# A change to a kernel

A Trainium2 kernel in raw Bass for eight cores. Each change is traced through the code before it is run; then its result is given, and at the end why.

## The inputs

From the reference program:

~~~python
D_MODEL = 1024
BATCH = 4
SEQ = 4096
DEPTH = 1
GRID_W = 64
HEAD_DIM = 64
N_NA_HEADS = D_MODEL // 128
NA_WIDTH = N_NA_HEADS * HEAD_DIM
WIN_H = 8
WIN_W = 16
N_FOURIER_GROUPS = 4
FOURIER_WIDTH = D_MODEL // 2
FOURIER_GROUP_DIM = FOURIER_WIDTH // N_FOURIER_GROUPS
IN_WIDTH = 3 * NA_WIDTH + FOURIER_WIDTH + 2 * D_MODEL
D_FF = 4 * D_MODEL
N_MOD = 6
EPS = 1e-6
def setup_inputs(seed: int = 0) -> dict:
    key = jax.random.key(seed)
    ks = jax.random.split(key, 18)
    f32 = jnp.float32
    def nrm(k, shape, fan_in):
        return jax.random.normal(k, shape, f32) * (fan_in ** -0.5)
    L = DEPTH
    return {
        "x": jax.random.normal(ks[0], (BATCH, SEQ, D_MODEL), f32),
        "c": jax.random.normal(ks[1], (BATCH, D_MODEL), f32),
        "norm1_w": 1.0 + 0.05 * jax.random.normal(ks[2], (L, D_MODEL), f32),
        "norm2_w": 1.0 + 0.05 * jax.random.normal(ks[3], (L, D_MODEL), f32),
        "w_ada": nrm(ks[4], (L, D_MODEL, N_MOD * D_MODEL), D_MODEL) * 0.5,
        "b_ada": 0.02 * jax.random.normal(ks[5], (L, N_MOD * D_MODEL), f32),
        "w_in": nrm(ks[6], (L, D_MODEL, IN_WIDTH), D_MODEL),
        "b_in": 0.02 * jax.random.normal(ks[7], (L, IN_WIDTH), f32),
        "q_norm_w": 1.0 + 0.05 * jax.random.normal(ks[8], (L, HEAD_DIM), f32),
        "k_norm_w": 1.0 + 0.05 * jax.random.normal(ks[9], (L, HEAD_DIM), f32),
        "rpb": 0.1 * jax.random.normal(ks[10], (L, N_NA_HEADS, 2 * WIN_H - 1, 2 * WIN_W - 1), f32),
        "w_na_out": nrm(ks[11], (L, NA_WIDTH, D_MODEL), NA_WIDTH),
        "w_fn_out": nrm(ks[12], (L, FOURIER_WIDTH, D_MODEL), FOURIER_WIDTH),
        "b_fn_out": 0.02 * jax.random.normal(ks[13], (L, D_MODEL), f32),
        "w_o": nrm(ks[14], (L, D_MODEL, D_MODEL), D_MODEL),
        "w_mlp_in": nrm(ks[15], (L, D_MODEL, D_FF), D_MODEL),
        "w_mlp_out": nrm(ks[16], (L, D_FF, D_MODEL), D_FF),
    }
~~~

## The kernel

This version passes the check below. Parts that the changes do not touch are left out, as marked.

~~~python
import contextlib
import numpy as np
import ml_dtypes
import concourse.bass as bass
import concourse.mybir as mybir
from concourse.bass_utils import run_bass_kernel_spmd
F32 = mybir.dt.float32
BF16 = mybir.dt.bfloat16
AF = mybir.ActivationFunctionType
ALU = mybir.AluOpType
AX = mybir.AxisListType
EPS = 1e-6
KB = 1024
ARENA_BYTES = 206 * KB
NEG = -30000.0
LAG = 2
BT_PARTS = (((0, 0, 256), (256, 384, 256)), ((0, 128, 128), (128, 384, 384)), ((0, 256, 640),))
BT_HEAD = 896
ZORD = [0, 32] + list(range(1, 32))
def phase_a_steps():
    qkv = [(kind, idx) for idx in range(4) for kind in "qkv"]
    fold = [x for i in range(8) for x in (qkv[i], ("w", i))] + [("b", 0)] + qkv[8:]
    last = ["q0", "k0", "v0", "q1", "k1", "v1", "q2", "k2", "m0", "q3", "k3", "v2", "K0", "K1", "V0", "K2", "K3", "m1",
            "V1", "v3"]
    groups = [["q0", "q1", "q2", "k0", "q3", "k1", "v0", "k2", "v1", "k3", "v2", "v3"],
              [kind + str(idx) for kind, idx in fold], [kind + str(idx) for kind, idx in qkv], last]
    order = [(g, name) for g, names in enumerate(groups) for name in names]
    base = [[g for g, _ in order].index(i) for i in range(4)]
    inject = {}
    def put(i, *what):
        inject.setdefault(i, []).append(what)
    for g, pairs in enumerate([((0, 2), (4, 3)), ((0, 4), (9, 5)), ((0, 6), (4, 7)), ((0, 8), (7, 9), (13, 10))]):
        for at, q in pairs:
            i = base[g] + at
            put(i, "S", 2 * q)
            put(i + 1, "S", 2 * q + 1)
            put(i + 2, "L", q)
            put(i + 3, "D", q)
            if q <= 8:
                put(i + 5, "B", q, 0)
                put(i + 7, "B", q, 1)
    for h in range(8):
        put(base[2] + 3 + 2 * h, "E", h)
    steps = [("B", 0, 0), ("B", 0, 1), ("B", 1, 0), ("B", 1, 1)]
    pend, seen, j = {}, set(), 0
    for p in range(len(order) + LAG):
        steps += inject.get(p, [])
        if p < len(order):
            g, name = order[p]
            o = 4 if name[0] in "KV" else g
            kind, idx = name[0].lower(), int(name[1])
            steps.append(("P", p, kind, idx, o, j if kind in "qk" else -1, o not in seen))
            seen.add(o)
            if kind in "qk":
                pend[p] = j
                j += 1
        if p - LAG in pend:
            steps.append(("Q", pend.pop(p - LAG)))
    return steps
def filler():
    fill = [[] for _ in range(129)]
    fill[0].append(("T", 0, 0))
    fill[1].append(("T", 0, 1))
    for M in range(8):
        b = 2 + 11 * M
        if M < 6:
            fill[b + 1].append(("S", 22 + 2 * M))
            fill[b + 4].append(("S", 23 + 2 * M))
            fill[b + 6].append(("L", 11 + M))
            fill[b + 7].append(("D", 11 + M))
        for t, h, at in ((0, 0, 1), (0, 1, 3), (1, 0, 7), (1, 1, 9)):
            fill[b + at].append(("V", M, t, h, 0))
            fill[b + at + 1].append(("V", M, t, h, 1))
        for t, e, at in ((0, 0, 6), (0, 1, 7), (1, 0, 11), (1, 1, 12)):
            fill[b + at].insert(0, ("X", M, t, e))
        if M < 7:
            fill[b + 5].append(("T", M + 1, 0))
            fill[b + 10].append(("T", M + 1, 1))
    for i in range(6):
        fill[8 + 10 * i].append(("m", 2 + i))
# ... lines 81 to 85 left out
def build_program():
    nc = bass.Bass("TRN2", target_bir_lowering=False)
    def din(name, shape, dt=F32):
        return nc.dram_tensor(name, list(shape), dt, kind="ExternalInput").ap()
# ... lines 90 to 105 left out
    out_d = nc.dram_tensor("out", [2048, 1024], F32, kind="ExternalOutput").ap()
    S_d = nc.dram_tensor("scr_rows", [64, 64, 512], BF16, kind="Internal").ap()
# ... lines 108 to 118 left out
    STEPS = phase_a_steps()
    PROJ = [s for s in STEPS if s[0] == "P"]
    NP = len(PROJ)
    QK = [s for s in PROJ if s[5] >= 0]
    NQ = len(QK)
    KJ = [s[5] for s in QK if s[2] == "k"]
    NK = len(KJ)
    EVP = {s[1]: n + 1 for n, s in enumerate(s for s in PROJ if s[5] < 0)}
    FIRST = {kind: min(s[1] for s in PROJ if s[2] == kind) for kind in "qkvwbm"}
    PM = [s[1] for s in PROJ if s[2] == "m"]
    PWB = max(s[1] for s in PROJ if s[2] in "wb")
    ITEMS = [(lp, h) for lp in range(16) for h in range(8)]
    FILL = filler()
    STEPS16 = [(qt, tb) for qt in range(4) for tb in range(4)]
    BEG, END, EVA, EVD = {}, {}, {}, {}
    def use_ends(key, by_act):
        END[key] = len(END) + 1
        if by_act:
            EVA[key] = len(EVA) + 1
        else:
            EVD[key] = len(EVD) + 1
# ... lines 140 to 152 left out
    AT = {n: key for key, n in BEG.items()}
    es = contextlib.ExitStack()
    with es:
        arena = es.enter_context(nc.sbuf_tensor("arena", [128, ARENA_BYTES // 2], BF16))
        PS_all = es.enter_context(nc.psum_tensor("ps_all", [128, 4096], F32))
        def sem(name):
            return es.enter_context(nc.semaphore(name))
        def V(off, shape, dt):
            n = int(np.prod(shape[1:]))
            esz = 2 if dt == BF16 else 4
            off = int(off)
            assert off % 4 == 0 and off + n * esz <= ARENA_BYTES, (off, shape)
            v = arena[0:shape[0], off // 2:(off + n * esz) // 2]
            if dt == F32:
                v = v.bitcast(F32)
            if len(shape) == 3:
                v = v.rearrange("p (a b) -> p a b", a=shape[1])
            elif len(shape) == 4:
                v = v.rearrange("p (a b c) -> p a b c", a=shape[1], b=shape[2])
            return v
        def bank(k):
            return PS_all[:, k * 512:(k + 1) * 512]
        def pair(k):
            return PS_all[:, k * 1024:(k + 1) * 1024]
        def bank_bf(k):
            return bank(k).bitcast(BF16)
        def bc(ap, shape):
            return ap.to_broadcast(list(shape))
# ... lines 181 to 188 left out
        gs1 = V(2368, [128, 8], F32)
        gs2 = V(2400, [128, 8], F32)
        ppx = V(2432, [128, 32], F32)
        sh1, sh2 = ppx[:, 0:8], ppx[:, 16:24]
# ... lines 193 to 203 left out
        hT_own = V(14 * KB, [128, 8, 2048], BF16)
# ... lines 205 to 229 left out
        XC_OFF = [155 * KB, 155 * KB + 2560, 155 * KB + 5120, 187 * KB, 187 * KB + 2560]
# ... lines 231 to 233 left out
        YT = V(80 * KB, [128, 4, 2048], BF16)
# ... lines 235 to 239 left out
        stga = [V(o * KB, [128, 512], F32) for o in (187, 191)]
        stgb = [V(o * KB, [128, 512], F32) for o in (189, 84)]
        mT = V(96 * KB, [128, 8, 2048], BF16)
        sa = [V((62 + i * 2) * KB, [128, 512], F32) for i in range(2)]
        sbg = [V((66 + i * 2) * KB, [128, 512], F32) for i in range(2)]
        t1 = [V((70 + i * 2) * KB, [128, 512], F32) for i in range(2)]
        t2 = [V((74 + i * 2) * KB, [128, 512], F32) for i in range(2)]
        stgo = [V((155 + i * 4) * KB, [128, 1024], F32) for i in range(2)]
        Wo = V(187 * KB, [128, 8, 1024], BF16)
        acc = [V((131 + 4 * g if g < 8 else 62 + 4 * (g - 8) if g < 12 else 80 + 4 * (g - 12)) * KB, [128, 1024], F32)
               for g in range(16)]
        W1q = [V(46 * KB, [128, 8, 1024], BF16), V(96 * KB, [128, 8, 1024], BF16)]
        W2q = [V(163 * KB, [128, 8, 1024], BF16), V(112 * KB, [128, 8, 1024], BF16)]
        stg2 = [V((179 + i * 4) * KB, [128, 1024], F32) for i in range(2)]
        h2T = V(14 * KB, [128, 8, 2048], BF16)
        xs2 = [V(o * KB, [128, 1024], BF16) for o in (128, 78, 203, 6)]
        junk2 = V(4 * KB, [128, 1024], BF16)
        aTq = [V((187 + i * 8) * KB, [128, 8, 512], BF16) for i in range(2)]
        sqf = [V(o * KB, [128, 512], F32) for o in (128, 203)]
        s_cst, s_sm, s_gbc = sem("cst_in"), sem("smalls_in"), sem("gbc_in")
        s_wa, s_sc, s_rep = [sem(f"wada_in{i}") for i in range(4)], sem("silu"), sem("silu_rep")
        s_mod, s_m1, s_vk, s_ak = sem("mod1_mm"), sem("mod1_ready"), sem("dve_own"), sem("act_own")
        s_win = {k: sem(f"w{k}_in") for k in "qrkvw"}
        s_ss, s_lnx = sem("x_ss"), sem("x_ln")
        s_x, s_rst, s_xs = [sem(f"x_in{i}") for i in range(3)], sem("x_rstd"), sem("xs_ready")
        s_tp, s_tpe = sem("tp_done"), sem("hT_ready")
        s_pj, s_pe_ev = sem("proj_done"), sem("proj_out")
        s_sq, s_bn, s_ln, s_rs, s_qk, s_kw = sem("qk_sq"), sem("qk_sum"), sem("qk_ln"), sem("qk_rstd"), sem("qk_normed"), sem("k_weighted")
        s_twb, s_bt, s_bte, s_wa2, s_m2 = sem("twb_in"), [sem(f"btab_in{i}") for i in range(8)], sem("btab_exp"), sem("wada2_in"), sem("mod2_ready")
        s_S, s_ex, s_P, s_PV = sem("scores"), sem("exp"), sem("probs"), sem("pv")
        s_rec, s_fin = sem("att_rec"), sem("att_norm")
        s_mu, s_mA, s_mD = sem("spare_mm"), sem("spare_act"), sem("spare_dve")
        s_x1w, s_xc, s_zB = [sem("x1_out0"), sem("x1_out1")], [sem(f"xc_in{i}") for i in range(5)], sem("z_lower")
        s_wna, s_wg, s_wf, s_wfn = sem("wna_in"), [sem(f"wg_in{i}") for i in range(4)], [sem("wf_in0"), sem("wf_in1")], sem("wfn_ready")
        s_mg, s_sa, s_sb, s_t1, s_t2, s_m = sem("mg_mm"), sem("sig_a"), sem("sig_b"), sem("mg_t1"), sem("mg_t2"), sem("mT_ready")
        s_so, s_wo = [sem("wo_in0"), sem("wo_in1")], sem("wo_ready")
        s_xr, s_C, s_acc = [sem(f"xr_in{i}") for i in range(4)], sem("wo_mm"), sem("acc_x1")
        s_xs2, s_tp2, s_h2 = sem("xs2_ready"), sem("tp2_done"), sem("h2T_ready")
        s_w1 = [sem("w1_in0"), sem("w1_in1")]
        s_st2, s_w2 = [sem("w2_in0"), sem("w2_in1")], sem("w2_ready")
        s_u, s_sqf, s_a, s_d, s_ac2, s_out = sem("up_mm"), sem("up_sq"), sem("up_act"), sem("down_mm"), sem("acc_add"), sem("out_done")
        def spare_free(e, key):
            n = BEG[key]
            if n >= 2:
                old = AT[n - 2]
                if old in EVA:
                    e.wait_ge(s_mA, EVA[old])
                else:
                    e.wait_ge(s_mD, EVD[old])
        def spare(key):
            return bank(6 + BEG[key] % 2)
        def zcols(k1):
            return Zv[:, k1:k1 + 1] if k1 in (0, 32) else Zv[:, k1:65 - k1:64 - 2 * k1]
        def pe_program(e):
            def mod2(out, i):
                if i in (0, 1, 6, 7):
                    for kc in range(8):
                        ins = e.matmul(out, lhsT=screp[:, kc, :], rhs=wada2[:, kc, :], start=(kc == 0), stop=(kc == 7))
                else:
                    for cb in range(4):
                        for kc in range(8):
                            ins = e.matmul(out[:, cb:cb + 1], lhsT=wada2[:, kc, cb * 128:(cb + 1) * 128],
                                           rhs=scb[:, kc:kc + 1], start=(kc == 0), stop=(kc == 7))
                return ins
            def transposes(q, half):
                b = 2 * q + half
                tp = bank_bf(b if b < 4 else 0)
                e.wait_ge(s_xs, 2 * q + 2)
                if b >= 4:
                    e.wait_ge(s_tpe, b)
                for k in range(4):
                    for t in range(2):
                        kc = 4 * half + k
                        ins = e.transpose(out=tp[:, k * 256 + t * 128:k * 256 + (t + 1) * 128],
                                          in_=xs[(2 * q + t) % 4][:, kc * 128:(kc + 1) * 128], identity=ident)
                ins.then_inc(s_tp)
            e.wait_ge(s_cst, 16)
            for q in range(2):
                for half in range(2):
                    transposes(q, half)
            e.wait_ge(s_rep, 1)
            for nb in range(4):
                e.wait_ge(s_wa[nb], 16)
                for cb in range(4):
                    for kc in range(8):
                        ins = e.matmul(bank(7)[:, nb * 4 + cb:nb * 4 + cb + 1],
                                       lhsT=wada_buf[nb][:, kc, cb * 128:(cb + 1) * 128], rhs=scb[:, kc:kc + 1],
                                       start=(kc == 0), stop=(kc == 7))
            ins.then_inc(s_mod)
            for s in STEPS:
                if s[0] == "B":
                    if s[1] >= 2:
                        transposes(s[1], s[2])
                elif s[0] == "P":
                    _, p, kind, idx, o, j, first = s
                    if first:
                        e.wait_ge(s_tpe, 4 * o + 4 if o < 4 else 18)
                    if p >= 6:
                        old = PROJ[p - 6]
                        if old[5] >= 0:
                            e.wait_ge(s_qk, old[5] + 1)
                        else:
                            e.wait_ge(s_pe_ev, EVP[p - 6])
                    if kind in "qkvw" and p == FIRST[kind]:
                        e.wait_ge(s_win[kind], 16 if kind == "q" else 32)
                    if (kind, idx, o) == ("q", 2, 0):
                        e.wait_ge(s_win["r"], 16)
                    out = bank(1 + p % 6)
                    hts = hT_own[:, :, o * 512:(o + 1) * 512] if o < 4 else hTh
                    n = 512 if o < 4 else 256
                    if kind in "qk":
# ... lines 351 to 377 left out
            def scores(it):
                lp, h = ITEMS[it]
                c1, hp = max(lp + 2, 3), h // 2
                if it >= 2:
                    e.wait_ge(s_ex, it)
                for jj in range(4 if lp < 2 else 5):
                    for t in range(2):
                        pr = slice(64 * t, 64 * t + 64)
                        ins = e.matmul(pair(t)[:, jj * 128:(jj + 1) * 128],
                                       lhsT=kT[pr, hp, (c1 - jj) * 128:(c1 - jj + 1) * 128],
                                       rhs=qT[pr, hp, lp * 128:(lp + 1) * 128], start=True, stop=True)
                ins.then_inc(s_S)
            def att_tp(lp):
                key = ("att", lp)
                e.wait_ge(s_fin, 2 * lp + 2)
                spare_free(e, key)
                tpa = spare(key).bitcast(BF16)
                attf = att[lp % 2].rearrange("p a b -> p (a b)")
                for hp in range(4):
                    ins = e.transpose(out=tpa[:, hp * 128:(hp + 1) * 128], in_=attf[:, hp * 128:(hp + 1) * 128],
                                      identity=ident)
                ins.then_inc(s_mu)
# ... lines 400 to 476 left out
            for it in range(32):
                oc, tb = it // 4, it % 4
                kb = 4 * (it % 2)
                cols = slice(tb * 512, (tb + 1) * 512)
                oA = slice(oc * 128, (oc + 1) * 128)
                oG = slice((oc % 2) * 128, (oc % 2 + 1) * 128)
                if it % 8 == 0:
                    e.wait_ge(s_wg[it // 8], 32)
                if it >= 2:
                    e.wait_ge(s_t2, it - 1)
                for kc in range(8):
                    e.matmul(bank(kb), lhsT=WgA[oc // 2][:, kc, oG], rhs=hT_own[:, kc, cols], start=(kc == 0), stop=(kc == 7))
                for kc in range(8):
                    e.matmul(bank(kb + 1), lhsT=WgB[oc // 2][:, kc, oG], rhs=hT_own[:, kc, cols], start=(kc == 0),
                             stop=(kc == 7))
                for hp in range(4):
                    e.matmul(bank(kb + 2), lhsT=Wna[:, hp, oA], rhs=attT[:, hp, cols], start=(hp == 0),
                             stop=(hp == 3))
                for gq in range(4):
                    ins = e.matmul(bank(kb + 3), lhsT=Wfn[:, gq, oA], rhs=YT[:, gq, cols], start=(gq == 0),
                                   stop=(gq == 3))
                ins.then_inc(s_mg)
            def tp2(q):
                e.wait_ge(s_xs2, 2 * q + 2)
                for half in range(2):
                    b = 2 * q + half
                    if b >= 2:
                        e.wait_ge(s_h2, b - 1)
                    for k in range(4):
                        for t in range(2):
                            kc = 4 * half + k
                            ins = e.transpose(out=bank_bf(4 + half)[:, k * 256 + t * 128:k * 256 + (t + 1) * 128],
                                              in_=xs2[(2 * q + t) % 4][:, kc * 128:(kc + 1) * 128], identity=ident)
                    ins.then_inc(s_tp2)
            e.wait_ge(s_t2, 32)
            e.wait_ge(s_m, 32)
            e.wait_ge(s_wo, 8)
            for g in range(16):
                if g >= 2:
                    e.wait_ge(s_acc, g - 1)
                for half in range(2):
                    hc = slice(half * 512, (half + 1) * 512)
                    for oc in range(8):
                        ins = e.matmul(pair(g % 2)[:, hc], lhsT=mT[:, oc, g * 128:(g + 1) * 128], rhs=Wo[:, oc, hc],
                                       start=(oc == 0), stop=(oc == 7))
                ins.then_inc(s_C)
                if g >= 3 and g % 2 == 1:
                    tp2((g - 3) // 2)
            tp2(7)
            def up(i):
                qt, tb = STEPS16[i]
                if tb == 0:
                    e.wait_ge(s_w1[qt % 2], 128 * (qt // 2 + 1))
                for fc in range(8):
                    n = 8 * i + fc
                    if n >= 4:
                        e.wait_ge(s_a, n - 3)
                    for kc in range(8):
                        ins = e.matmul(bank(n % 4), lhsT=W1q[qt % 2][:, kc, fc * 128:(fc + 1) * 128],
                                       rhs=h2T[:, kc, tb * 512:(tb + 1) * 512], start=(kc == 0), stop=(kc == 7))
                    ins.then_inc(s_u)
            def down(i):
                qt, tb = STEPS16[i]
                if tb == 0:
                    e.wait_ge(s_w2, 8 * (qt + 1))
                e.wait_ge(s_a, 8 * (i + 1))
                for tl in range(4):
                    for half in range(2):
                        n = 8 * i + 2 * tl + half
                        if n >= 4:
                            e.wait_ge(s_ac2, n - 3)
                        hc = slice(half * 512, (half + 1) * 512)
                        for fc in range(8):
                            ins = e.matmul(bank(4 + n % 4), lhsT=aTq[i % 2][:, fc, tl * 128:(tl + 1) * 128],
                                           rhs=W2q[qt % 2][:, fc, hc], start=(fc == 0), stop=(fc == 7))
                        ins.then_inc(s_d)
            e.wait_ge(s_acc, 16)
            e.wait_ge(s_h2, 16)
            up(0)
            for i in range(16):
                if i + 1 < 16:
                    up(i + 1)
                down(i)
        def act_program(e):
            own = 0
            def square(n):
                e.wait_ge(s_x[n % 3], 16 * (n // 3 + 1))
                e.activation(out=junk, in_=xin[n % 3], func=AF.Square, accum_out=stat[:, n:n + 1]).then_inc(s_ss)
            def rnorm(q):
                st = stat[:, 2 * q:2 * q + 2]
                e.wait_ge(s_ss, 2 * q + 2)
                e.activation(out=st, in_=st, func=AF.Ln, scale=1.0, bias=eps1k).then_inc(s_lnx)
                e.wait_ge(s_lnx, q + 1)
                e.activation(out=st, in_=st, func=AF.Exp, scale=-0.5).then_inc(s_rst)
            e.wait_ge(s_sm, 16)
            e.activation(out=sc_sb, in_=c_sb, func=AF.Silu).then_inc(s_sc)
            e.wait_ge(s_vk, 1)
            for q in range(2):
                for n in (2 * q, 2 * q + 1):
                    if n >= 1:
                        e.wait_ge(s_ss, n)
                    square(n)
                rnorm(q)
            for s in STEPS:
                if s[0] == "S":
                    e.wait_ge(s_ss, s[1])
                    square(s[1])
                elif s[0] == "L":
                    rnorm(s[1])
                elif s[0] == "P" and s[5] >= 0:
                    p, j = s[1], s[5]
                    n = 512 if s[4] < 4 else 256
                    bcol = s[3] + (4 if s[2] == "k" else 0)
                    e.wait_ge(s_pj, p + 1)
                    if j >= 3:
                        e.wait_ge(s_bn, j - 2)
                    e.activation(out=sq[j % 3][:, 0:n], in_=bank(1 + p % 6)[:, 0:n], func=AF.Square,
                                 bias=bin_pp[:, bcol:bcol + 1], scale=1.0).then_inc(s_sq)
                elif s[0] == "Q":
                    j = s[1]
# ... lines 597 to 599 left out
                    if j >= 2:
                        e.wait_ge(s_qk, j - 1)
                    e.activation(out=rs, in_=bank(7)[:, 0:n], func=AF.Ln, scale=1.0, bias=eps64).then_inc(s_ln)
                    e.wait_ge(s_ln, j + 1)
                    e.activation(out=rs, in_=rs, func=AF.Exp, scale=-0.5).then_inc(s_rs)
                elif s[0] == "E":
                    h = s[1]
                    e.wait_ge(s_bt[h], 16)
                    e.activation(out=btab[:, h, :], in_=btab[:, h, :], func=AF.Exp).then_inc(s_bte)
            def exp(it):
                nk = 512 if it < 16 else 640
                e.wait_ge(s_S, it // 2 + 1)
                if it >= 3:
                    e.wait_ge(s_P, it - 2)
                e.activation(out=tmpS[it % 3][:, 0:nk], in_=pair(it % 2)[:, 0:nk], func=AF.Exp).then_inc(s_ex)
            def fill(f):
                if f[0] == "S":
# ... lines 617 to 620 left out
                elif f[0] == "V" and f[4] == 1:
                    _, M, t, h, _ = f
                    e.wait_ge(s_mu, END[f[:4]])
                    if M >= 1:
                        e.wait_ge(s_mu, END[("X", M - 1, t, 1)])
                    e.activation(out=Vb[2 * t + h], in_=spare(f[:4]), func=AF.Copy).then_inc(s_mA)
                elif f[0] == "X" and f[3] == 1:
                    _, M, t, _ = f
                    e.wait_ge(s_mu, END[f])
                    if M >= 1:
                        e.wait_ge(s_x1w[t], 32 * M)
                    e.activation(out=X1b[t][:, 1, :], in_=spare(f), func=AF.Copy).then_inc(s_mA)
                elif f[0] == "Z":
                    k1 = f[1]
# ... lines 635 to 637 left out
                    if k1 == 0:
                        e.wait_ge(s_PV, 96)
                    e.activation(out=zcols(k1)[64:128], in_=zin[64:128, 1, 0:w], func=AF.Copy).then_inc(s_zB)
            e.wait_ge(s_qk, NQ)
            exp(0)
# ... lines 643 to 650 left out
            for it in range(32):
                oc, kb, st = it // 4, 4 * (it % 2), it % 2
                e.wait_ge(s_mg, it + 1)
                if it >= 2:
                    e.wait_ge(s_t2, it - 1)
                e.activation(out=sa[st], in_=bank(kb), func=AF.Sigmoid, bias=bin_pp[:, 16 + oc:17 + oc],
                             scale=1.0).then_inc(s_sa)
                e.activation(out=sbg[st], in_=bank(kb + 1), func=AF.Sigmoid, bias=bin_pp[:, 24 + oc:25 + oc],
                             scale=1.0).then_inc(s_sb)
            e.wait_ge(s_wo, 8)
            for g in range(16):
                st = stat[:, 40 + g:41 + g]
                e.wait_ge(s_acc, g + 1)
                e.activation(out=junk2, in_=acc[g], func=AF.Square, accum_out=st).then_inc(s_ak)
                own += 1
                e.wait_ge(s_ak, own)
                e.activation(out=st, in_=st, func=AF.Ln, scale=1.0, bias=eps1k).then_inc(s_ak)
                own += 1
                e.wait_ge(s_ak, own)
                e.activation(out=st, in_=st, func=AF.Exp, scale=-0.5).then_inc(s_ak)
                own += 1
                e.wait_ge(s_ak, own)
                if g >= 4:
                    e.wait_ge(s_tp2, 2 * ((g - 4) // 2) + 2)
                e.activation(out=xs2[g % 4], in_=acc[g], func=AF.Copy, scale=st).then_inc(s_xs2)
            for n in range(128):
                e.wait_ge(s_u, n + 1)
                if n >= 2:
                    e.wait_ge(s_a, n - 1)
                e.activation(out=sqf[n % 2], in_=bank(n % 4), func=AF.Square).then_inc(s_sqf)
        def dve_program(e):
            own = 0
# ... lines 683 to 694 left out
            def scale_x(q):
                e.wait_ge(s_rst, q + 1)
                if q >= 11:
                    e.wait_ge(s_mu, END[("T", q - 11, 1)])
                elif q >= 2:
                    e.wait_ge(s_tp, 2 * (q - 2) + 2)
                for n in (2 * q, 2 * q + 1):
                    e.tensor_scalar(out=xs[n % 4], in0=xin[n % 3], scalar1=stat[:, n:n + 1], scalar2=None,
                                    op0=ALU.mult).then_inc(s_xs)
# ... lines 704 to 708 left out
            e.wait_ge(s_vk, own)
            e.scalar_tensor_tensor(out=gs1, in0=ppx[:, 8:16], scalar=1.0, in1=n1w32, op0=ALU.add,
                                   op1=ALU.mult).then_inc(s_m1)
            e.wait_ge(s_m1, 1)
            def mod2(out, i, signal):
                sec, half = (4 + i) // 2, (4 + i) % 2
                if sec in (2, 5):
                    dst = (gate1_bc if sec == 2 else gate2_bc)[:, half * 512:(half + 1) * 512]
                    if i == 0:
                        e.wait_ge(s_gbc, 32)
                    e.tensor_tensor(out=dst, in0=out, in1=dst, op=ALU.add).then_inc(signal)
                else:
                    c0 = (sec - 1) * 8 + half * 4
                    e.tensor_tensor(out=ppx[:, c0:c0 + 4], in0=out[:, 0:4],
                                    in1=bada_pp[:, sec * 8 + half * 4:sec * 8 + half * 4 + 4], op=ALU.add).then_inc(signal)
            for s in STEPS:
                if s[0] == "D":
                    scale_x(s[1])
                elif s[0] == "B":
                    _, q, half = s
                    b = 2 * q + half
                    dst = hT_own[:, :, q * 256:(q + 1) * 256] if q < 8 else hTh
                    e.wait_ge(s_tp, b + 1)
                    for k in range(4):
                        kc = 4 * half + k
                        tp = bank_bf(b if b < 4 else 0)
                        ins = e.tensor_scalar(out=dst[:, kc, :], in0=tp[:, k * 256:(k + 1) * 256],
                                              scalar1=gs1[:, kc:kc + 1], scalar2=sh1[:, kc:kc + 1], op0=ALU.mult,
                                              op1=ALU.add)
                    ins.then_inc(s_tpe)
                elif s[0] == "P":
                    _, p, kind, idx, o, j, first = s
                    k = 1 + p % 6
                    if kind in "qk":
                        continue
                    e.wait_ge(s_pj, p + 1)
                    if kind == "v":
# ... lines 746 to 768 left out
            def probs(it):
                lp, h = ITEMS[it]
                e.wait_ge(s_ex, it + 1)
                if it < 8:
                    e.wait_ge(s_bte, h + 1)
                if it >= 4:
                    e.wait_ge(s_PV, it - 3)
                for a, b, nk in BT_PARTS[min(lp, 2)]:
                    ins = e.tensor_tensor(out=Pb[it % 4][:, a:a + nk], in0=tmpS[it % 3][:, a:a + nk],
                                          in1=btab[:, h, b:b + nk], op=ALU.mult)
                ins.then_inc(s_P)
            def att_rec(lp, half):
                hs = slice(half * 4, half * 4 + 4)
                e.wait_ge(s_PV, 8 * lp + 4 * half + 4)
                if lp >= 2:
                    e.wait_ge(s_fin, 2 * lp - 2)
                e.reciprocal(out=rec[lp % 2][:, hs], in_=Ops[half][:, :, 64]).then_inc(s_rec)
            def att_norm(lp, half):
                hs = slice(half * 4, half * 4 + 4)
                e.wait_ge(s_rec, 2 * lp + half + 1)
                if lp >= 2 and half == 0:
                    e.wait_ge(s_mu, END[("att", lp - 2)])
                e.tensor_tensor(out=att[lp % 2][:, hs, :], in0=Ops[half][:, :, 0:64],
                                in1=bc(rec[lp % 2][:, hs].unsqueeze(2), [128, 4, 64]), op=ALU.mult).then_inc(s_fin)
            def att_out(lp):
                key = ("att", lp)
                e.wait_ge(s_mu, END[key])
                e.tensor_tensor(out=attT[:, :, lp * 128:(lp + 1) * 128],
                                in0=spare(key).bitcast(BF16)[:, 0:512].rearrange("p (a b) -> p a b", a=4),
                                in1=bc(bin_pp[:, 8:12].unsqueeze(2), [128, 4, 128]), op=ALU.add).then_inc(s_mD)
# ... lines 799 to 862 left out
            for it in range(32):
                oc, kb, st = it // 4, 4 * (it % 2), it % 2
                e.wait_ge(s_sa, it + 1)
                if it >= 2:
                    e.wait_ge(s_m, it - 1)
                e.tensor_tensor(out=t1[st], in0=bank(kb + 2), in1=sa[st], op=ALU.mult).then_inc(s_t1)
                e.wait_ge(s_sb, it + 1)
                e.scalar_tensor_tensor(out=t2[st].rearrange("p (l c) -> p l c", l=8),
                                       in0=bank(kb + 3).rearrange("p (c l) -> p l c", l=8),
                                       scalar=bfn_pp[:, oc:oc + 1], in1=sbg[st].rearrange("p (l c) -> p l c", l=8),
                                       op0=ALU.add, op1=ALU.mult).then_inc(s_t2)
            e.wait_ge(s_m2, 1)
            def h2(q):
                for half in range(2):
                    b = 2 * q + half
                    e.wait_ge(s_tp2, b + 1)
                    for k in range(4):
                        kc = 4 * half + k
                        ins = e.tensor_scalar(out=h2T[:, kc, q * 256:(q + 1) * 256],
                                              in0=bank_bf(4 + half)[:, k * 256:(k + 1) * 256],
                                              scalar1=gs2[:, kc:kc + 1], scalar2=sh2[:, kc:kc + 1], op0=ALU.mult,
                                              op1=ALU.add)
                    ins.then_inc(s_h2)
            for g in range(16):
                e.wait_ge(s_C, g + 1)
                e.wait_ge(s_xr[g % 4], 16 * (g // 4 + 1))
                e.tensor_tensor(out=acc[g], in0=pair(g % 2), in1=acc[g], op=ALU.add).then_inc(s_acc)
                if g >= 3 and g % 2 == 1:
                    h2((g - 3) // 2)
            h2(7)
            def relu2(i):
                if i >= 2:
                    e.wait_ge(s_d, 8 * (i - 1))
                for fc in range(8):
                    n = 8 * i + fc
                    e.wait_ge(s_sqf, n + 1)
                    e.scalar_tensor_tensor(out=aTq[i % 2][:, fc, :], in0=bank(n % 4), scalar=0.0, in1=sqf[n % 2],
                                           op0=ALU.is_gt, op1=ALU.mult).then_inc(s_a)
            relu2(0)
            for i in range(16):
                if i + 1 < 16:
                    relu2(i + 1)
                qt, tb = STEPS16[i]
                for tl in range(4):
                    for half in range(2):
                        n, g = 8 * i + 2 * tl + half, 4 * tb + tl
                        hc = slice(half * 512, (half + 1) * 512)
                        e.wait_ge(s_d, n + 1)
                        if qt >= 1 and tl == 0 and half == 0:
                            e.wait_ge(s_ac2, 8 * (i - 4) + 8)
                        e.tensor_tensor(out=acc[g][:, hc], in0=bank(4 + n % 4), in1=acc[g][:, hc], op=ALU.add).then_inc(s_ac2)
        def pool_program(e):
            for nb in range(4):
                e.dma_start(out=wada_buf[nb], in_=wada_v[:, :, nb * 512:(nb + 1) * 512]).then_inc(s_wa[nb], 16)
            for i in range(2):
                e.dma_start(out=Wqkv[0][:, :, 256 * i:256 * i + 256],
                            in_=win_v[:, :, 256 * i:256 * i + 256]).then_inc(s_win["qr"[i]], 16)
            for i, kind in ((1, "k"), (2, "v")):
                for hf in range(2):
                    ks = slice(4 * hf, 4 * hf + 4)
                    e.dma_start(out=Wqkv[i][:, ks, :], in_=win_v[:, ks, i * 512:(i + 1) * 512]).then_inc(s_win[kind], 16)
            def wada2_in(i):
                e.dma_start(out=wada2, in_=wada_v[:, :, (4 + i) * 512:(5 + i) * 512]).then_inc(s_wa2, 16)
            for s in STEPS:
                if s[0] == "P":
                    p = s[1]
                    if p == 4:
                        e.wait_ge(s_pj, 4)
                        for hf in range(2):
                            gs = slice(2 * hf, 2 * hf + 2)
                            e.dma_start(out=wuT[:, gs, :], in_=wuT_v[:, gs, :]).then_inc(s_win["w"], 16)
                    elif p in (16, 20):
                        e.wait_ge(s_pj, p)
# ... lines 936 to 972 left out
            for it in range(32):
                e.wait_ge(s_t1, it + 1)
                e.wait_ge(s_t2, it + 1)
                e.tensor_tensor(out=mT[:, it // 4, (it % 4) * 512:(it % 4 + 1) * 512], in0=t1[it % 2], in1=t2[it % 2],
                                op=ALU.add).then_inc(s_m)
                if it % 3 == 2 and nwo < 8:
                    e.wait_ge(s_so[nwo % 2], 16 * (nwo // 2 + 1))
                    e.tensor_tensor(out=Wo[:, nwo, :], in0=stgo[nwo % 2], in1=gate1_bc, op=ALU.mult).then_inc(s_wo)
                    nwo += 1
            def w1(qt):
                for kc in range(8):
                    e.dma_start(out=W1q[qt % 2][:, kc, :],
                                in_=w1_v[:, kc, qt * 1024:(qt + 1) * 1024]).then_inc(s_w1[qt % 2], 16)
            def w2(qt, fc):
                i = qt * 8 + fc
                e.wait_ge(s_st2[i % 2], 16 * (i // 2 + 1))
                e.tensor_tensor(out=W2q[qt % 2][:, fc, :], in0=stg2[i % 2], in1=gate2_bc, op=ALU.mult).then_inc(s_w2)
            e.wait_ge(s_mg, 32)
            e.wait_ge(s_xr[3], 16)
            w1(0)
            for fc in range(8):
                w2(0, fc)
            e.wait_ge(s_C, 16)
            for qt in range(1, 4):
                if qt >= 2:
                    e.wait_ge(s_u, 32 * (qt - 1))
                w1(qt)
                if qt >= 2:
                    e.wait_ge(s_d, 32 * (qt - 1))
                for fc in range(8):
                    w2(qt, fc)
        def sp_program(e):
            e.dma_start(out=smalls, in_=smalls_d).then_inc(s_sm, 16)
            e.dma_start(out=cst, in_=cst_d).then_inc(s_cst, 16)
            def x_in(n):
                if n >= 3:
                    e.wait_ge(s_xs, n - 2)
                src = x_d[n * 128:(n + 1) * 128, :] if n < 18 else xcol_v[n - 18]
                e.dma_start(out=xin[n % 3], in_=src).then_inc(s_x[n % 3], 16)
            for n in range(18):
                if n == 4:
                    e.wait_ge(s_win["q"], 16)
                x_in(n)
            e.dma_start(out=gate1_bc, in_=bada_d[:, 2048:3072].partition_broadcast(128)).then_inc(s_gbc, 16)
            e.dma_start(out=gate2_bc, in_=bada_d[:, 5120:6144].partition_broadcast(128)).then_inc(s_gbc, 16)
            for n in range(18, 24):
                x_in(n)
            def rows_out(M, t):
                e.wait_ge(s_mD, EVD[("X", M, t, 0)])
                e.wait_ge(s_mA, EVA[("X", M, t, 1)])
                for c in range(2):
                    e.dma_start(out=S_d[:, 2 * M + t + 16 * c::32, :],
                                in_=X1b[t][64 * c:64 * c + 64]).then_inc(s_x1w[t], 16)
            def wfn_in(r):
                if r >= 2:
                    e.wait_ge(s_wfn, r - 1)
                cs = slice((r % 2) * 512, (r % 2 + 1) * 512)
                e.dma_start(out=stga[r % 2], in_=wfna_v[:, r // 2, cs]).then_inc(s_wf[r % 2], 16)
                e.dma_start(out=stgb[r % 2], in_=wfnb_v[:, r // 2, cs]).then_inc(s_wf[r % 2], 16)
            def cols_in(c):
                i = c % 5
                if c >= 5:
                    e.wait_ge(s_mu, END[("Z", 2 * (c - 5) + 1)])
                e.dma_start(out=Xc[i], in_=S_v[2 * c:2 * c + 2].rearrange("k p c -> p k c")).then_inc(s_xc[i], 16)
                e.dma_start(out=Tc[i].rearrange("p a b -> p (a b)"), in_=tw_d[c]).then_inc(s_xc[i], 16)
# ... lines 1038 to 1055 left out
            e.wait_ge(s_mu, END[("Z", ZORD[-1])])
            for i in range(8):
                if i >= 2:
                    e.wait_ge(s_wo, i - 1)
                e.dma_start(out=stgo[i % 2], in_=wo_v[:, i, :]).then_inc(s_so[i % 2], 16)
            def w2_in(i):
                if i >= 2:
                    e.wait_ge(s_w2, i - 1)
                e.dma_start(out=stg2[i % 2], in_=w2_v[:, i, :]).then_inc(s_st2[i % 2], 16)
            e.wait_ge(s_mg, 32)
            e.wait_ge(s_m, 32)
            e.wait_ge(s_wo, 8)
            for g in range(16):
                if g >= 4:
                    e.wait_ge(s_acc, g - 3)
                e.dma_start(out=acc[g], in_=x_d[g * 128:(g + 1) * 128, :]).then_inc(s_xr[g % 4], 16)
                if g % 2 == 1:
                    w2_in(g // 2)
            for i in range(8, 32):
                w2_in(i)
            for n in range(48, 64):
                e.wait_ge(s_ac2, 2 * n + 2)
                e.dma_start(out=out_d[(n - 48) * 128:(n - 47) * 128, :], in_=acc[n - 48]).then_inc(s_out, 16)
            e.wait_ge(s_out, 16 * 16)
        with nc.Block() as block:
            @block.tensor
            def _(e):
                pe_program(e)
            @block.scalar
            def _(e):
                act_program(e)
            @block.vector
            def _(e):
                dve_program(e)
            @block.gpsimd
            def _(e):
                pool_program(e)
            @block.sync
            def _(e):
                sp_program(e)
    return nc
def _rows(hf):
    return np.arange(64) if hf == 0 else np.arange(63, -1, -1)
def _bias_tables(rpb, hf):
    R = _rows(hf)
# ... lines 1101 to 1105 left out
    cidx = np.clip(kcol[:, None] - qcol[None, :] + 15, 0, 30)
    for n, (lp, m) in enumerate([(0, m) for m in range(6, 2, -1)] + [(2, m) for m in range(4, -6, -1)]):
        for a in range(2):
            e = m % 2
# ... lines 1110 to 1117 left out
_DFT_CACHE = {}
def _dft_tables(hf):
    if hf in _DFT_CACHE:
        return _DFT_CACHE[hf]
    R = _rows(hf)
# ... lines 1123 to 1131 left out
    scale = 1.0 / np.sqrt(4096.0 * 128.0)
# ... lines 1133 to 1152 left out
def _pp(v, n):
    return np.ascontiguousarray(np.asarray(v, np.float32).reshape(n, 128).T)
_NC_CACHE = {}
def make_in_maps(inputs):
# ... lines 1157 to 1183 left out
    qkw = np.stack([np.tile(f("q_norm_w")[0], 2), np.tile(f("k_norm_w")[0], 2)], axis=1)
    btabs = [_bias_tables(rpb, hf) for hf in range(2)]
    in_maps = []
    for core in range(8):
        b, hf = core // 2, core % 2
        R = _rows(hf)
# ... lines 1190 to 1202 left out
def assemble(results, dtype=np.float32):
    out = np.empty((4, 4096, 1024), dtype)
    for core in range(8):
        b, hf = core // 2, core % 2
        R = _rows(hf)[:32]
        o = np.asarray(results[core]["out"]).reshape(32, 64, 1024)
        out[b].reshape(64, 64, 1024)[R] = o
    return out
def kernel(**inputs):
    if "nc" not in _NC_CACHE:
        _NC_CACHE["nc"] = build_program()
    nc = _NC_CACHE["nc"]
    in_maps = make_in_maps(inputs)
    res = run_bass_kernel_spmd(nc, in_maps, core_ids=list(range(8)))
    return assemble(res.results)
~~~

## The check

Each version is built for the chip and then run in the instruction-level simulator with its race detector on. The run must end, and the outputs must be finite and agree with the reference within bounds. A version can fail by a data race, a semaphore race, a deadlock, NaN or inf, wrong values, a read of memory that it has not written, or a refusal by the build. The simulator fills memory that was never written with NaN and refuses most reads of bytes that still belong to an earlier tile. The race detector takes semaphore waits and drains, with what follows from them, as order. Queue order serves between TensorE's matmuls and transposes, except in the row-tile case below; on another engine it does not order a compute instruction's write after an earlier compute instruction's read, whatever the distance. It also counts as data races, when nothing orders them, two engines on one PSUM bank and 32-partition quadrant, reads included; two matmuls from different row tiles of one tiling mode into one bank and quadrant; and two Pool instructions in which different Q7 cores both read or both write the same 16 partitions, the cores being counted from each operand's start partition. A wait on an engine's compute instruction covers its earlier compute instructions. Most reads of SBUF or PSUM bytes last written under another tensor's name are refused, padding included.

## Change 1, to the kernel above

~~~diff
--- before.py
+++ after.py
@@ -29,18 +29,24 @@
     inject = {}
     def put(i, *what):
         inject.setdefault(i, []).append(what)
-    for g, pairs in enumerate([((0, 2), (4, 3)), ((0, 4), (9, 5)), ((0, 6), (4, 7)), ((0, 8), (7, 9), (13, 10))]):
-        for at, q in pairs:
-            i = base[g] + at
-            put(i, "S", 2 * q)
-            put(i + 1, "S", 2 * q + 1)
-            put(i + 2, "L", q)
-            put(i + 3, "D", q)
-            if q <= 8:
-                put(i + 5, "B", q, 0)
-                put(i + 7, "B", q, 1)
+    cost = {"w": 0.2, "b": 0.2, "K": 0.5, "V": 0.5}
+    at = [0]
+    for _, name in order:
+        at.append(at[-1] + cost.get(name[0], 1))
+    def ahead(t):
+        return max(1, next(i for i, u in enumerate(at) if u >= min(t, at[-1])))
+    halo = next(i for i, (_, name) in enumerate(order) if name == "K0")
+    due = [(q, at[base[q // 2]] - 2 - 5 * (1 - q % 2)) for q in range(2, 8)] + [(8, at[halo] - 2), (9, at[-1]), (10, at[-1])]
+    for q, t in due:
+        put(ahead(t - 7.5), "S", 2 * q)
+        put(ahead(t - 6.5), "S", 2 * q + 1)
+        put(ahead(t - 5), "L", q)
+        put(ahead(t - 4.2), "D", q)
+        if q <= 8:
+            put(ahead(t - 1.5), "B", q, 0)
+            put(ahead(t), "B", q, 1)
     for h in range(8):
-        put(base[2] + 3 + 2 * h, "E", h)
+        put(base[2] - 3 + 3 * h, "E", h)
     steps = [("B", 0, 0), ("B", 0, 1), ("B", 1, 0), ("B", 1, 1)]
     pend, seen, j = {}, set(), 0
     for p in range(len(order) + LAG):
@@ -246,8 +252,8 @@
         t2 = [V((74 + i * 2) * KB, [128, 512], F32) for i in range(2)]
         stgo = [V((155 + i * 4) * KB, [128, 1024], F32) for i in range(2)]
         Wo = V(187 * KB, [128, 8, 1024], BF16)
-        acc = [V((131 + 4 * g if g < 8 else 62 + 4 * (g - 8) if g < 12 else 80 + 4 * (g - 12)) * KB, [128, 1024], F32)
-               for g in range(16)]
+        acc = [V(o * KB, [128, 1024], F32)
+               for o in [155, 159] + list(range(131, 155, 4)) + list(range(62, 78, 4)) + list(range(80, 96, 4))]
         W1q = [V(46 * KB, [128, 8, 1024], BF16), V(96 * KB, [128, 8, 1024], BF16)]
         W2q = [V(163 * KB, [128, 8, 1024], BF16), V(112 * KB, [128, 8, 1024], BF16)]
         stg2 = [V((179 + i * 4) * KB, [128, 1024], F32) for i in range(2)]
@@ -255,14 +261,14 @@
         xs2 = [V(o * KB, [128, 1024], BF16) for o in (128, 78, 203, 6)]
         junk2 = V(4 * KB, [128, 1024], BF16)
         aTq = [V((187 + i * 8) * KB, [128, 8, 512], BF16) for i in range(2)]
-        sqf = [V(o * KB, [128, 512], F32) for o in (128, 203)]
+        sqf = [V(o * KB, [128, 512], F32) for o in (128, 78)]
         s_cst, s_sm, s_gbc = sem("cst_in"), sem("smalls_in"), sem("gbc_in")
         s_wa, s_sc, s_rep = [sem(f"wada_in{i}") for i in range(4)], sem("silu"), sem("silu_rep")
         s_mod, s_m1, s_vk, s_ak = sem("mod1_mm"), sem("mod1_ready"), sem("dve_own"), sem("act_own")
         s_win = {k: sem(f"w{k}_in") for k in "qrkvw"}
         s_ss, s_lnx = sem("x_ss"), sem("x_ln")
         s_x, s_rst, s_xs = [sem(f"x_in{i}") for i in range(3)], sem("x_rstd"), sem("xs_ready")
-        s_tp, s_tpe = sem("tp_done"), sem("hT_ready")
+        s_tp, s_tpe, s_tpa = sem("tp_done"), sem("hT_ready"), sem("hT_ready_act")
         s_pj, s_pe_ev = sem("proj_done"), sem("proj_out")
         s_sq, s_bn, s_ln, s_rs, s_qk, s_kw = sem("qk_sq"), sem("qk_sum"), sem("qk_ln"), sem("qk_rstd"), sem("qk_normed"), sem("k_weighted")
         s_twb, s_bt, s_bte, s_wa2, s_m2 = sem("twb_in"), [sem(f"btab_in{i}") for i in range(8)], sem("btab_exp"), sem("wada2_in"), sem("mod2_ready")
@@ -306,7 +312,7 @@
                 tp = bank_bf(b if b < 4 else 0)
                 e.wait_ge(s_xs, 2 * q + 2)
                 if b >= 4:
-                    e.wait_ge(s_tpe, b)
+                    e.wait_ge(s_tpe, b - 2)
                 for k in range(4):
                     for t in range(2):
                         kc = 4 * half + k
@@ -333,7 +339,9 @@
                 elif s[0] == "P":
                     _, p, kind, idx, o, j, first = s
                     if first:
-                        e.wait_ge(s_tpe, 4 * o + 4 if o < 4 else 18)
+                        e.wait_ge(s_tpe, 4 * o + 2 if o < 4 else 16)
+                        if o == 0:
+                            e.wait_ge(s_tpa, 1)
                     if p >= 6:
                         old = PROJ[p - 6]
                         if old[5] >= 0:
@@ -508,10 +516,11 @@
                             ins = e.transpose(out=bank_bf(4 + half)[:, k * 256 + t * 128:k * 256 + (t + 1) * 128],
                                               in_=xs2[(2 * q + t) % 4][:, kc * 128:(kc + 1) * 128], identity=ident)
                     ins.then_inc(s_tp2)
-            e.wait_ge(s_t2, 32)
-            e.wait_ge(s_m, 32)
+            e.wait_ge(s_t2, 31)
             e.wait_ge(s_wo, 8)
             for g in range(16):
+                if g % 4 == 0:
+                    e.wait_ge(s_m, 29 + g // 4)
                 if g >= 2:
                     e.wait_ge(s_acc, g - 1)
                 for half in range(2):
@@ -520,17 +529,22 @@
                         ins = e.matmul(pair(g % 2)[:, hc], lhsT=mT[:, oc, g * 128:(g + 1) * 128], rhs=Wo[:, oc, hc],
                                        start=(oc == 0), stop=(oc == 7))
                 ins.then_inc(s_C)
+                if g == 3:
+                    e.wait_ge(s_t2, 32)
                 if g >= 3 and g % 2 == 1:
                     tp2((g - 3) // 2)
-            tp2(7)
             def up(i):
                 qt, tb = STEPS16[i]
                 if tb == 0:
                     e.wait_ge(s_w1[qt % 2], 128 * (qt // 2 + 1))
+                if qt == 0:
+                    e.wait_ge(s_h2, 4 * tb + 4)
                 for fc in range(8):
                     n = 8 * i + fc
                     if n >= 4:
                         e.wait_ge(s_a, n - 3)
+                    else:
+                        e.wait_ge(s_acc, 15 + n // 2)
                     for kc in range(8):
                         ins = e.matmul(bank(n % 4), lhsT=W1q[qt % 2][:, kc, fc * 128:(fc + 1) * 128],
                                        rhs=h2T[:, kc, tb * 512:(tb + 1) * 512], start=(kc == 0), stop=(kc == 7))
@@ -550,12 +564,13 @@
                             ins = e.matmul(bank(4 + n % 4), lhsT=aTq[i % 2][:, fc, tl * 128:(tl + 1) * 128],
                                            rhs=W2q[qt % 2][:, fc, hc], start=(fc == 0), stop=(fc == 7))
                         ins.then_inc(s_d)
-            e.wait_ge(s_acc, 16)
-            e.wait_ge(s_h2, 16)
             up(0)
+            tp2(7)
             for i in range(16):
                 if i + 1 < 16:
                     up(i + 1)
+                if i == 0:
+                    e.wait_ge(s_h2, 16)
                 down(i)
         def act_program(e):
             own = 0
@@ -577,6 +592,13 @@
                         e.wait_ge(s_ss, n)
                     square(n)
                 rnorm(q)
+            e.wait_ge(s_m1, 1)
+            for q in range(2):
+                for kc in range(4, 8):
+                    ins = e.activation(out=hT_own[:, kc, q * 256:(q + 1) * 256],
+                                       in_=bank_bf(2 * q + 1)[:, (kc - 4) * 256:(kc - 3) * 256], func=AF.Identity,
+                                       scale=gs1[:, kc:kc + 1], bias=sh1[:, kc:kc + 1])
+            ins.then_inc(s_tpa)
             for s in STEPS:
                 if s[0] == "S":
                     e.wait_ge(s_ss, s[1])
@@ -729,6 +751,8 @@
                     b = 2 * q + half
                     dst = hT_own[:, :, q * 256:(q + 1) * 256] if q < 8 else hTh
                     e.wait_ge(s_tp, b + 1)
+                    if b in (1, 3):
+                        continue
                     for k in range(4):
                         kc = 4 * half + k
                         tp = bank_bf(b if b < 4 else 0)
@@ -889,7 +913,6 @@
                 e.tensor_tensor(out=acc[g], in0=pair(g % 2), in1=acc[g], op=ALU.add).then_inc(s_acc)
                 if g >= 3 and g % 2 == 1:
                     h2((g - 3) // 2)
-            h2(7)
             def relu2(i):
                 if i >= 2:
                     e.wait_ge(s_d, 8 * (i - 1))
@@ -899,6 +922,7 @@
                     e.scalar_tensor_tensor(out=aTq[i % 2][:, fc, :], in0=bank(n % 4), scalar=0.0, in1=sqf[n % 2],
                                            op0=ALU.is_gt, op1=ALU.mult).then_inc(s_a)
             relu2(0)
+            h2(7)
             for i in range(16):
                 if i + 1 < 16:
                     relu2(i + 1)
@@ -1011,7 +1035,7 @@
                 e.dma_start(out=xin[n % 3], in_=src).then_inc(s_x[n % 3], 16)
             for n in range(18):
                 if n == 4:
-                    e.wait_ge(s_win["q"], 16)
+                    e.wait_ge(s_wa[3], 16)
                 x_in(n)
             e.dma_start(out=gate1_bc, in_=bada_d[:, 2048:3072].partition_broadcast(128)).then_inc(s_gbc, 16)
             e.dma_start(out=gate2_bc, in_=bada_d[:, 5120:6144].partition_broadcast(128)).then_inc(s_gbc, 16)
@@ -1062,13 +1086,15 @@
                 if i >= 2:
                     e.wait_ge(s_w2, i - 1)
                 e.dma_start(out=stg2[i % 2], in_=w2_v[:, i, :]).then_inc(s_st2[i % 2], 16)
-            e.wait_ge(s_mg, 32)
-            e.wait_ge(s_m, 32)
             e.wait_ge(s_wo, 8)
             for g in range(16):
+                if g == 8:
+                    e.wait_ge(s_m, 32)
                 if g >= 4:
                     e.wait_ge(s_acc, g - 3)
                 e.dma_start(out=acc[g], in_=x_d[g * 128:(g + 1) * 128, :]).then_inc(s_xr[g % 4], 16)
+                if g == 1:
+                    e.wait_ge(s_mg, 32)
                 if g % 2 == 1:
                     w2_in(g // 2)
             for i in range(8, 32):
~~~

### Trace

1. The hunks, in order.
 - `phase_a_steps`: S/L/D/B steps are placed from a cost model (`at`, `ahead`, `due`); E moves to `base[2] - 3 + 3 * h`.
 - `acc`: order of addresses; `sqf[1]` moves from 203 to 78 KB.
 - New `s_tpa`; the `s_tpe` thresholds drop by 2; ACT evicts banks 1 and 3; DVE skips b = 1, 3.
 - Wo loop on PE: `s_t2` 31, staged `s_m`, `s_t2` 32 at g == 3; `up(0)` goes before `tp2(7)`, with waits on `s_h2` and `s_acc`.
 - DVE: `relu2(0)` before `h2(7)`.
 - SP: `s_wa[3]` at n == 4; `s_mg` and `s_m` waits move inside the acc loop.

2. The cost table by hand. Group sizes are 12, 21, 12, 20, so `base` = [0, 12, 33, 45] and there are 65 projections. Group 1 holds 12 qkv entries at 1 and 9 w/b entries at 0.2, so `at[12]` = 12, `at[33]` = 25.8, `at[45]` = 37.8. The last group has 12 entries at 1 (`at[57]` = 49.8), then K0 K1 V0 K2 K3 at 0.5 (`at[62]` = 52.3), m1 (53.3), V1 (53.8), v3, so `at[65]` = 54.8. K0 is at index 57.

3. Due times: q2 5, q3 10, q4 18.8, q5 23.8, q6 30.8, q7 35.8, q8 47.8, q9 54.8, q10 54.8. First trips: q2 puts S4, S5, L2, D2 all at 1, in that order, B at 4 and 5. q3 puts S6 at 3, S7 at 4, L3 at 5, D3 at 6, B at 9 and 10. Does q3's `x_in(7)` get its slot? It waits for `s_xs` 5, raised by D2 at index 1, which is earlier. That one holds.

4. Middle trips: q4 gives S8 at 12, S9 at 13, L4 at 15, D4 at 17, B at 21 and 23. q5 gives S10 at 19, S11 at 21, L5 at 23, D5 at 25, B at 30 and about 31, before base 33. q6 and q7 have their last B near 43, before 45. q8: S16 at 48, S17 at 49, L8 at 50, D8 at 51, B at 54 and about 55, before 57. Squares stay in increasing n to here.

5. Last trips: q9 and q10 share t = 54.8. `put(ahead(t - 7.5), "S", 2 * q)` asks for 47.3; `at[54]` = 46.8 and `at[55]` = 47.8, so S18 and S20 both land at index 55. `put(ahead(t - 6.5), "S", 2 * q + 1)` asks for 48.3; `at[56]` = 48.8, so S19 and S21 land at index 56. Rounding is no issue, as these values lie half a unit apart. The ACT order is therefore S18, S20, ..., S19, S21, L9, L10.

6. Does ACT tolerate that order? Its step line is `e.wait_ge(s_ss, s[1])` then `square(s[1])`, and each `square` raises `s_ss` by 1. Squares 0 to 17 leave 18; S18 passes its wait for 18 and leaves 19. S20 then waits for `s_ss` 20. The only printed increments come from `square` on ACT itself, and the next one, S19, stands behind this wait in the same program. ACT stops there for good.

7. Could the slot chain also stall? `x_in(n)` waits for `s_xs` n - 2, so `x_in(21)` needs `s_xs` 19, raised by D9. D9 waits for `s_rst` 10, raised by L9, which ACT issues only after S21, and S21 needs `x_in(21)`. Three `xin` slots cannot hold four squared tiles before a scaling, so even a repaired square order would meet this second cycle.

8. Early evictions. DVE now counts b=0 as 1, b=2 as 2, and b >= 4 as b - 1. Transposes of b = 4 wait for 2 and of b = 5 wait for 3, both right for bank 0. First projections wait for 2, 6, 10, 14 and 16, matching b = 2, 7, 11, 15, 17, and o = 0 adds `s_tpa` 1. ACT's `bank_bf(2 * q + 1)` and `(kc - 4) * 256` match the transpose layout. ACT's order after `s_tp` comes through `s_m1`; the lines that wait for the modulation matmuls are left out. Identity with [128, 1] scale and bias is legal from PSUM to SBUF, since the Trainium skill allows element-aligned bf16 reads there.

9. Wo loop. `mT` for rows of tb needs its 28 + tb, so `s_m` 29 + tb is exact. Banks 0-3 last serve it = 30, and `s_t2` 31 follows its `s_sa` and `s_sb`; banks 4-7 wait for `s_t2` 32 at g == 3, before `tp2(0)`. Both agree with the bank rule of the PSUM page.

10. Acc buffers. Slots 0 and 1 at 155 and 159 overlay `stgo`, closed by `e.wait_ge(s_wo, 8)`. Slots 2-7 follow `s_mg` 32. Slots 8-11 over `sa`, `sbg`, `t1`, `t2` follow `s_m` 32 at g == 8. Slots 12-15 over `YT` follow `s_mg` 32.

11. Tail. `up(0)` takes banks 0, 1 after `s_acc` 15 and banks 2, 3 after 16, matching `pair(0)` for g = 14 and `pair(1)` for g = 15. `sqf[0]` and `sqf[1]` overlay `xs2[0]` and `xs2[1]`, last read by `tp2(6)`, which precedes the matmul behind `s_u`. `tp2(7)` reads `xs2[2]` and `xs2[3]` at 203 and 6, untouched by `sqf` now. `h2(7)` behind `relu2(0)` is met by PE after `up(0)`, and `down(0)` waits for `s_h2` 16. No cycle appears there.

12. Weighing. The phase-A cycle on ACT is certain on every schedule and is met long before the tail; the slot cycle at `x_in(21)` is a second one of the same kind. Nothing printed earlier gives a race or a refusal. The forecast is that the run would stop with ACT waiting for `s_ss` 20, and PE and DVE stopping behind it.

Verdict before the run: it deadlocks (chance of passing: 3 in 100).

### Result

The version deadlocked.

~~~text
DeadlockException: Deadlock detected!
simulate(): machine quiescent with 5 timeline(s) still parked — deadlock:
  Core 0: ACT waits for an instruction of its own.
  Core 0: ACT is stuck at I-7434 (EventSemaphore, just before kernel.py:579): x_ss (Sem118) is 19 and must be >= 20. ACT I-7436 (Activation, kernel.py:579) would add 1, but comes 2 instructions after this wait, on the same engine; 14 more instructions would add to it.
  Core 0: PL is stuck at I-10828 (EventSemaphore, just before kernel.py:973): qk_normed (Sem134) is 30 and must be >= 32. DVE I-9051 (TensorScalarPtr, kernel.py:791) would add 1, but comes 1 instruction after I-9050, where DVE is stuck; 5 more instructions would add to it.
  Core 0: DVE is stuck at I-9050 (EventSemaphore, just before kernel.py:791): qk_rstd (Sem133) is 30 and must be >= 31. ACT I-7450 (Activation, kernel.py:626) would add 1, but comes 16 instructions after I-7434, where ACT is stuck; 5 more instructions would add to it.
  Core 0: SP is stuck at I-11130 (EventSemaphore, just before kernel.py:1035): xs_ready (Sem124) is 18 and must be >= 19. DVE I-9057 (TensorScalarPtr, kernel.py:724) would add 1, but comes 7 instructions after I-9050, where DVE is stuck; 15 more instructions would add to it.
  Core 0: PE is stuck at I-940 (EventSemaphore, just before kernel.py:384): qk_sq (Sem130) is 31 and must be >= 32. ACT I-7439 (Activation, kernel.py:615) would add 1, but comes 5 instructions after I-7434, where ACT is stuck; 4 more instructions would add to it.
~~~

## Trying a fix

Steps 5 and 6 found this: `x_ss` 19 against 20 is S18 done and S20 waiting, while S19 (I-7436) stands behind it on ACT. A repair must finish q9's scaling before S21, as step 7 requires; giving q9 an earlier due time does both.

~~~diff
--- before.py
+++ after.py
@@ -37,5 +37,5 @@
         return max(1, next(i for i, u in enumerate(at) if u >= min(t, at[-1])))
     halo = next(i for i, (_, name) in enumerate(order) if name == "K0")
-    due = [(q, at[base[q // 2]] - 2 - 5 * (1 - q % 2)) for q in range(2, 8)] + [(8, at[halo] - 2), (9, at[-1]), (10, at[-1])]
+    due = [(q, at[base[q // 2]] - 2 - 5 * (1 - q % 2)) for q in range(2, 8)] + [(8, at[halo] - 2), (9, at[-1] - 5), (10, at[-1])]
     for q, t in due:
         put(ahead(t - 7.5), "S", 2 * q)
~~~

With q9 due at 49.8, S18 lands at 50, S19 at 51, L9 near 52 and D9 at 53, ahead of S20 at 55 and S21 at 56. D8 at 51 precedes S19, so `x_in(19)` gets its slot; D9 frees `x_in(21)`. D10 stays at 59, after both q8 transposes. The remaining risk is the tail, which the deadlock never let run, and the left-out lines. Chance of passing: 86 in 100.

The patched version passed the check.

The pass confirms that the order on ACT was the fault: the one-line patch cures it and keeps the cost model, giving up only the shared due time of q9 and q10. In the cause, "S19 (I-7436)" is false: I-7436 is S20's own square, and S19 comes later. The pass also fits the acc, `sqf` and tail hunks, though no run tested them alone, and the patched version was not run on a chip.

## Why change 1 failed

The rule is in the code: a counting wait that only its own engine feeds must stand behind as many increments as it counts. `square(n)` stands behind a wait for `s_ss` n, so squares must be placed in increasing n. In the original kernel the offsets `(7, 9), (13, 10)` kept D9 at index 55, ahead of S20 at 58. The Trainium skill's page on debugging hangs names unsatisfiable semaphore waits as a cause of hangs, so a chip would hang as well.

The trace in hindsight. Step 6, on the order found in step 5, decided it. One detail of step 6 is false: the next increment behind the wait is not S19 but S20's own square, and S19 comes after it; the verdict does not change. Step 7's second cycle follows from the code too. SP is parked at its wait, with `xs_ready` at 18 and needing 19 from D9, but ACT's stall alone would hold it there, so the message does not show that cycle by itself. The patched version lacks it, since D9 at 53 precedes S21 at 56. Step 8 left ACT's order behind the modulation matmuls to omitted lines; the pass of the patched version shows no fault there in the simulator, nor in the tail of steps 9 to 11.

To carry over. When a schedule is generated from due times, list the resulting order of the last entries, especially two with the same due time, and compare each counting wait with the increments placed before it on that engine. Check likewise that the slots can hold everything read before the first release.
